# A change to a kernel

A Trainium2 kernel in Tile for eight cores. Each change is traced through the code before it is run; then its result is given, and at the end why.

## The inputs

From the reference program:

~~~python
D_MODEL = 1024
BATCH = 1
SEQ = 256
DEPTH = 2
CTX_LEN = 256
GRID_W = 64
FN_GROUPS = 4
FN_GROUP_DIM = 128
FN_WIDTH = FN_GROUPS * FN_GROUP_DIM
DA_HEADS = 4
DA_HEAD_DIM = 64
DA_V_DIM = 2 * DA_HEAD_DIM
DA_QK_WIDTH = DA_HEADS * 2 * DA_HEAD_DIM
DA_V_WIDTH = DA_HEADS * DA_V_DIM
DA_Q_BLOCK = 128
NA_HEADS = 8
NA_HEAD_DIM = 64
NA_WIDTH = NA_HEADS * NA_HEAD_DIM
NA_ROWS = 8
NA_COLS = 16
NA_Q_BLOCK_W = 16
NA_K_BLOCK_W = 32
ROPE_THETA = 10000.0
ROPE_AXIS_DIM = DA_HEAD_DIM // 2
N_BRANCH = 3
PROJ_SPLITS = (
    FN_WIDTH,
    FN_WIDTH + DA_QK_WIDTH,
    FN_WIDTH + 2 * DA_QK_WIDTH,
    FN_WIDTH + 2 * DA_QK_WIDTH + DA_V_WIDTH,
    FN_WIDTH + 2 * DA_QK_WIDTH + DA_V_WIDTH + NA_WIDTH,
    FN_WIDTH + 2 * DA_QK_WIDTH + DA_V_WIDTH + 2 * NA_WIDTH,
    FN_WIDTH + 2 * DA_QK_WIDTH + DA_V_WIDTH + 3 * NA_WIDTH,
)
PROJ_WIDTH = PROJ_SPLITS[-1] + N_BRANCH * D_MODEL
D_FF = 2816
CONV_W = 3
N_MOD = 6
NORM_EPS = 1e-6
SUBLN_EPS = 1e-5
NEG_INF = -1e30
def setup_float32(seed: int = 0) -> dict:
    key = jax.random.key(0)
    ks = jax.random.split(key, 24)
    f32 = jnp.float32
    def nrm(k, shape, s):
        return s * jax.random.normal(k, shape, f32)
    L, D = DEPTH, D_MODEL
    return {
        "x": nrm(ks[0], (BATCH, SEQ, D), 1.0),
        "c": nrm(ks[1], (BATCH, D), 1.0),
        "ctx": nrm(ks[2], (BATCH, CTX_LEN, D), 1.0),
        "c_ctx": nrm(ks[3], (D,), 1.0),
        "w_ada": nrm(ks[4], (L, D, N_MOD * D), 0.5 * D ** -0.5),
        "b_ada": nrm(ks[5], (L, N_MOD * D), 0.02),
        "g_mix": 1.0 + nrm(ks[6], (L, D), 0.02),
        "g_ffn": 1.0 + nrm(ks[7], (L, D), 0.02),
        "w_in": nrm(ks[8], (L, D, PROJ_WIDTH), D ** -0.5),
        "b_gate": nrm(ks[9], (L, N_BRANCH * D), 0.02),
        "w_a": nrm(ks[10], (L, FN_WIDTH, D), FN_WIDTH ** -0.5),
        "lam": nrm(ks[11], (L, 4, DA_HEAD_DIM), 0.1),
        "subln_g": 1.0 + nrm(ks[12], (L, DA_V_DIM), 0.02),
        "w_b": nrm(ks[13], (L, DA_V_WIDTH, D), DA_V_WIDTH ** -0.5),
        "rpb": nrm(ks[14], (L, NA_HEADS, 2 * NA_ROWS - 1, 2 * NA_COLS - 1), 0.1),
        "w_c": nrm(ks[15], (L, NA_WIDTH, D), NA_WIDTH ** -0.5),
        "w_out": nrm(ks[16], (L, D, D), D ** -0.5),
        "w_up": nrm(ks[17], (L, D, 2 * D_FF), D ** -0.5),
        "conv_w": nrm(ks[18], (L, CONV_W, 2 * D_FF), CONV_W ** -0.5),
        "conv_b": nrm(ks[19], (L, 2 * D_FF), 0.02),
        "w_down": nrm(ks[20], (L, D_FF, D), D_FF ** -0.5),
        "g_final": 1.0 + nrm(ks[21], (D,), 0.02),
    }
def setup_float32(seed=0):
    import zlib
    import numpy as np
    out = dict(_drawn_inputs(seed))
    spreads = {}
    factors = {'g_mix': 8.0,
     'g_ffn': 6.693,
     'b_gate': 8.0,
     'lam': 3.766,
     'subln_g': 8.0,
     'rpb': 8.0,
     'conv_b': 7.135,
     'g_final': 2.749}
    for name, (base, spread) in spreads.items():
        noise = np.random.default_rng([zlib.crc32(name.encode()), seed]).standard_normal(out[name].shape)
        drawn = base * np.exp(spread * noise) if base else spread * noise
        out[name] = __import__('jax').numpy.asarray(drawn.astype(out[name].dtype))
    for name, factor in factors.items():
        out[name] = (out[name] * factor).astype(out[name].dtype)
    return out
def setup_inputs():
    return {k: jnp.asarray(v).astype(jnp.bfloat16) for k, v in setup_float32(0).items()}
~~~

## The kernel

This version passes the check below. Parts that the changes do not touch are left out, as marked.

~~~python
import math
from contextlib import ExitStack
import ml_dtypes
import numpy as np
import concourse.bass as bass
import concourse.tile as tile
from concourse import mybir
F32 = mybir.dt.float32
F16 = mybir.dt.float16
BF16 = mybir.dt.bfloat16
I32 = mybir.dt.int32
ACT = mybir.ActivationFunctionType
ALU = mybir.AluOpType
AX = mybir.AxisListType
GROUPS = [list(range(8))]
D = 1024
FF = 2816
FFC = FF // 8
# ... lines 19 to 25 stand in the diff
    def __init__(self, sch, key, fn, args, kw, xch=None):
        self.key, self.fn, self.args, self.kw, self.xch = key, fn, args, kw, xch
        if xch is not None:
            self.w, self.r, self.dur = [xch[0].tensor.name], [xch[1].tensor.name], xch[2]
            return
        a = [v for v in list(args) + list(kw.values()) if isinstance(v, bass.AP)]
        o = a[0]
        self.w = [o.tensor.name]
        self.r = [v.tensor.name for v in a[1:]]
        if "accum_out" in kw:
            self.w.append(kw["accum_out"].tensor.name)
        if "bias" in kw and isinstance(kw["bias"], bass.AP):
            self.r.append(kw["bias"].tensor.name)
# ... lines 39 to 41 left out
        psum = any(v in sch.psum for v in self.w + self.r)
# ... lines 43 to 48 left out
        elif key == "S":
            self.dur = (200 + n) / 1200.0
        else:
# ... lines 52 to 61 left out
            elif not psum and (nm in ("tensor_copy", "tensor_scalar") or nm == "tensor_tensor" and all(v.dtype in (F16, BF16) for v in a)):
                acc = 2
            self.dur = ((120 if psum else 60) + m / acc) / 960.0
class Alt:
    def __init__(self, *ops):
        self.ops = ops
class Proxy:
    def __init__(self, sch, key, eng):
        self._s, self._k, self._e = sch, key, eng
    def __getattr__(self, nm):
# ... lines 72 to 78 stand in the diff
        self.free = {"T": 0.0, "S": 1.5, "V": 0.5, "X": 0.0, "P": 0.0}
        self.ready, self.use, self.psum, self.slots, self.first = {}, {}, {}, {}, {}
        self.dma_t = 1.5
        self.q = []
        self.log = []
        self.ll = []
        self.streams = []
        self.cnt = {}
    def dma(self, o, cost):
        self.ready[o.tensor.name] = (self.dma_t + 4.0, "D")
    def load(self, o, cost, lk):
# ... lines 90 to 93 left out
        q.append((s, cost))
        self.dma_t = s
        self.ll.append((o.tensor.name, s, cost))
        self.ready[o.tensor.name] = (s + cost + 2.4, "D")
# ... lines 98 to 103 left out
    def spawn(self, g, prio):
        self.streams.append([g, prio, None, False])
    def adv(self, st):
        while True:
            if st[2] is None:
                self.moved = True
                try:
                    st[2] = next(st[0])
                except StopIteration:
                    st[3] = True
# ... lines 114 to 120 stand in the diff
                return False
            st[2] = None
    def est(self, op):
        k = op.key
        t = self.free[k]
        for n in op.r:
            if n in self.ready:
# ... lines 128 to 134 left out
    def go(self):
        while True:
# ... lines 137 to 139 left out
            while i < len(self.streams):
                st = self.streams[i]
                i += 1
                if st[3] or not self.adv(st):
                    continue
                if isinstance(st[2], Alt):
                    op = min(st[2].ops, key=lambda o: self.est(o) + o.dur)
                else:
                    op = st[2]
                t = self.est(op)
                c = t + self.BIAS * st[1]
                if best is None or c < best[0]:
                    best = (c, t, st, op)
# ... lines 153 to 159 left out
            _, t, st, op = best
# ... lines 161 to 166 left out
            st[2] = None
# ... lines 168 to 199 left out
def _tables():
# ... lines 201 to 209 left out
        for tt in range(2):
# ... lines 211 to 227 left out
    c0 = np.clip(c - 8, 0, 48)
# ... lines 229 to 239 left out
def kernel(tc: tile.TileContext, ins: dict, outs: list) -> None:
    nc = tc.nc
    T, SY = nc.tensor, nc.sync
# ... lines 243 to 255 left out
    cpool = es.enter_context(tc.sbuf_pool(name="consts", bufs=1))
    wpool = es.enter_context(tc.sbuf_pool(name="weights", bufs=1))
    apool = es.enter_context(tc.sbuf_pool(name="acts", bufs=1))
# ... lines 259 to 265 left out
    sch = Sched()
    raw_v, raw_s, raw_t = nc.vector, nc.scalar, nc.tensor
    V, S, T = Proxy(sch, "V", nc.vector), Proxy(sch, "S", nc.scalar), Proxy(sch, "T", nc.tensor)
    live = {k: 0 for k in pools}
    def palloc(shape, dt, tag, name="p"):
        pool, n = pools[tag]
        yield lambda: live[tag] < n
        live[tag] += 1
        t = pool.tile(shape, dt, name=name, tag=tag)
        sch.psum[t.name] = tag
        sch.bind(tag, n, t.name)
        return t
    def pfree(*ts):
        for t in ts:
            tag = sch.psum[t.name]
            live[tag] -= 1
            sch.slots[tag].append(sch.use.get(t.name, 0.0))
    def wt(shape, dt, name, bufs=2):
        return work.tile(shape, dt, name=name, tag=name, bufs=bufs)
    loads = []
    look = [2]
    def load(o, i, cost=1.456):
# ... lines 288 to 294 left out
        sch.load(o, cost, lk)
# ... lines 296 to 302 left out
    def cp(o, i, sc=None):
        if sc is None:
            return Alt(S.copy(o, i), V.tensor_copy(o, i))
        return Alt(S.mul(o, i, sc), V.tensor_scalar(o, i, sc, None, op0=ALU.mult))
# ... lines 307 to 313 left out
    cst = cpool.tile([16, 128], BF16, name="cst")
    raw_s.dma_start(out=cst[0:8, :], in_=ins["c"][0].rearrange("(k p) -> k p", p=128))
    raw_s.dma_start(out=cst[8:16, :], in_=ins["c_ctx"].rearrange("(k p) -> k p", p=128))
    tb = cpool.tile([128, 384], BF16, name="tb")
    raw_s.dma_start(out=tb[:], in_=d_tb[:, :])
    identb, antib, okm, negm = tb[:, 0:128], tb[:, 128:256], tb[:, 256:320], tb[:, 320:384]
    stga = cpool.tile([128, 128], BF16, name="stga")
# ... lines 321 to 323 left out
    xin = cpool.tile([32, 2, D], BF16, name="xin")
    nc.gpsimd.dma_start(out=xin[:, 1, :], in_=ins["ctx"][0])
    nc.gpsimd.dma_start(out=xin[:, 0, :], in_=ins["x"][0])
    for t_, v_ in ((cst, 3.0), (tb, 3.3), (stga, 7.0), (xin, 7.3)):
        sch.ready[t_.name] = (v_, "D")
    onesb = cpool.tile([128, 128], BF16, name="onesb")
    raw_v.memset(onesb[:], 1.0 / D)
    onesf = cpool.tile([1, 160], F32, name="onesf")
    raw_v.memset(onesf[:, 0:32], 1.0)
    raw_v.memset(onesf[:, 32:160], 1e-6)
    junkr = onesb[:].unsqueeze(1).broadcast_to([128, 4, 128])
    def idle(n):
        if live["mm"] >= NMM:
            return
        t_ = pmm.tile([128, 4, 128], F32, name="jk", tag="mm")
        for _ in range(n):
            raw_t.matmul(t_[:], onesb[:], junkr, start=True, stop=True)
            sch.log.append(("T", sch.free["T"], 0.263, "jk", "idle"))
# ... lines 342 to 347 stand in the diff
    win = ins["w_in"]
    rpb = ins["rpb"][:, :, :, :].rearrange("l h a b -> (l h a b)")
    cw = ins["conv_w"].rearrange("l w (a n) -> (l w a) n", a=2)
    cb = ins["conv_b"].rearrange("l (a n) -> (l a) n", a=2)
    wa0 = wpool.tile([128, 8, 256], BF16, name="wa0", tag="ada")
    load(wa0[:], wada[0, :, bass.ds(pid * 256, 256)].rearrange("(k p) c -> p k c", p=128))
    t16 = cpool.tile([128, 512], F16, name="t16")
    ident16, perm16, cdsd = t16[:, 0:128], t16[:, 128:256], t16[:, 256:512]
    tf = cpool.tile([128, 640], F32, name="tf")
    identf, ropeC, ropeS = tf[:, 0:128], tf[:, 128:384], tf[:, 384:640]
    rq = cpool.tile([128, 256], F32, name="rq")
    ropeQC, ropeQS = rq[:, 0:128], rq[:, 128:256]
    halft = cpool.tile([128, 2, 2, 128], F16, name="halft")
    lamt = cpool.tile([128, 512], BF16, name="lamt")
    biasR = [cpool.tile([128, 2, 4, 64], BF16, name=f"bias{l}") for l in range(2)]
    biasT = [cpool.tile([128, 2, 4, 64], BF16, name=f"biasm{l}") for l in range(2)]
# ... lines 364 to 367 left out
    def sdma(o, i, cost=0.05):
# ... lines 369 to 373 left out
        return Op(sch, "P", do, (), {}, xch=(o, o, cost))
# ... lines 375 to 380 left out
    def smalls():
        yield need("a00")
# ... lines 383 to 386 left out
        for l in range(2):
            yield sdma(stg[8 + 3 * l:11 + 3 * l, :],
                       ins["b_gate"][l].rearrange("(j c) -> j c", c=D)[:, bass.ds(gpid * 128, 128)])
# ... lines 390 to 392 left out
        for t in range(3):
            w_ = FT[t]
# ... lines 395 to 401 left out
    def load_win(l):
# ... lines 403 to 405 left out
        for nm, off in order:
            if nm in ("bv", "cv"):
                t_ = vv[:, :, 0 if nm == "bv" else 1, :]
            else:
                tt = wpool.tile([128, 8, 128], BF16, name=f"w{nm}{l}", tag=f"w{nm}")
# ... lines 411 to 418 left out
    def load_rest(l):
# ... lines 420 to 431 left out
        for ab in range(2):
            load_k(w["up"][:, ab], ins["w_up"][l, :, bass.ds(pid * FFC + ab * FF, FFC)], 2.0, 2 + 2 * l)
        w["down"] = wpool.tile([128, 3, D], BF16, name=f"wdown{l}")
# ... lines 435 to 437 left out
        if l == 0:
            w["ada_1"] = wpool.tile([128, 8, 768], BF16, name="wa1", tag="ada")
# ... lines 440 to 447 left out
    flags = {}
    def need(*ks):
        return lambda: all(k in flags for k in ks)
    RC = -5.0 / 16.0
    def rsq(x, y, tmp, tm2):
        yield V.tensor_scalar(y.bitcast(I32), x.bitcast(I32), -0.5, 1597463007.0, op0=ALU.mult, op1=ALU.add)
        yield V.tensor_tensor(tmp, y, y, ALU.mult)
        yield V.tensor_tensor(tmp, tmp, x, ALU.mult)
        yield V.scalar_tensor_tensor(tm2, tmp, -21.0 / 5.0, tmp, op0=ALU.add, op1=ALU.mult)
        yield V.scalar_tensor_tensor(tm2, tm2, 7.0, tmp, op0=ALU.add, op1=ALU.mult)
        yield V.scalar_tensor_tensor(y, tm2, -7.0, y, op0=ALU.add, op1=ALU.mult)
    def exchange(dst, src, mode, pat, stream, cost=1.456):
        def do():
            with tc.collective(replica_groups=GROUPS, shared_outs=[dst], sems=1, stream=stream) as cc:
                (recv,) = cc.sems
                inc = cc.remote_dma_broadcast_einops(dst, src, remote_sem=recv, **{mode: pat})
                cc.wait_inc(recv, inc, acquire=[dst])
        return Op(sch, "X", do, (), {}, xch=(dst, src, cost))
    def ada(w, nt, boff, name):
        ps = yield from palloc([128, nt, 4], F32, "sm", "adap")
        for i in range(nt):
            for k in range(8):
                yield T.matmul(ps[:, i, :], w[:, k, i * 128:(i + 1) * 128], cs[:, :, k], start=(k == 0), stop=(k == 7))
        mine = cpool.tile([128, nt, 2], F32, name=f"mine_{name}")
        hi = cpool.tile([128, nt, 2], F32, name=f"hi_{name}")
        yield V.tensor_copy(hi[:], ps[:, :, 0:2])
        op = V.tensor_tensor(mine[:], hi[:], ps[:, :, 2:4], ALU.add)
        if name == "0a":
            op.cap = first_inst
        yield op
        if name == "0a":
            after(loads[3], first_inst[0])
        pfree(ps)
# ... lines 481 to 486 stand in the diff
        g = cpool.tile([128, 8, 2], F32, name=name)
        yield V.scalar_tensor_tensor(g[:], scv, 1.0, bc(vecg[:, goff:goff + 8], [128, 8, 2], 2), op0=ALU.add, op1=ALU.mult)
        return g
    def ssq_mm(ps, sq):
        yield T.matmul(ps[:], onesf[:, 32:160], onesf[:, 0:32], start=True, stop=False)
        for k in range(8):
            yield T.matmul(ps[:], onesb[:], sq[:, k, :], start=False, stop=(k == 7))
    def rsq_of(ps, st):
        y = wt([128, 32], F32, f"rs{st}")
        t1 = wt([128, 32], F32, f"rt{st}")
        t2 = wt([128, 32], F32, f"ru{st}")
        yield from rsq(ps[:], y[:], t1[:], t2[:])
        pfree(ps)
# ... lines 500 to 502 left out
    for s in (1, 0):
        hT[s] = apool.tile([128, 8, 32], F32, name=f"h{s}")
        hn[s] = apool.tile([128, 8, 32], F32, name=f"hn{s}")
    vec = cpool.tile([128, 192], F32, name="vec")
    vecg = cpool.tile([128, 136], F32, name="vecg")
    cs = cpool.tile([128, 4, 8], F16, name="cs")
    bgh = cpool.tile([128, 6], F32, name="bgh")
    lams = [cpool.tile([128, 1], F32, name=f"lam{l}") for l in range(2)]
    sgs = [cpool.tile([128, 1], F32, name=f"sg{l}") for l in range(2)]
    def acc(tiles):
        return lambda k, sl=slice(0, 256): tiles[k // 4][:, k % 4, sl]
    def gather_half(a, name, s, hh):
        full = apool.tile([128, 4, 256], F16, name=f"af{hh}_{name}", tag="af", bufs=6)
        yield exchange(full[:], a[:], "repeat", "R p k t -> S p k (R t)", "cx"[1 - s] + "ab"[hh], 0.75)
        return full
    def mod_gather(t, y, shv, name, s):
        tiles = []
        for hh in range(2):
            ks = slice(4 * hh, 4 * hh + 4)
            if y is not None:
                yield V.tensor_tensor(t[:, ks, :], t[:, ks, :], bc(y, [128, 4, 32], 1), ALU.mult)
            a = apool.tile([128, 4, 32], F16, name=f"a{hh}_{name}", tag=f"a{s}{hh}", bufs=2)
            op = V.tensor_tensor(a[:], t[:, ks, :], bc(shv[:, ks], [128, 4, 32], 2), ALU.add)
            if name in ("f0", "f1") and hh == 1:
                op.cap = gate_inst if name == "f0" else second_inst
            yield op
            if name in ("f0", "f1") and hh == 1:
                after(loads[6 if name == "f0" else 5], op.cap[0])
            tiles.append((yield from gather_half(a, name, s, hh)))
        return acc(tiles)
    def half_gt(v, name):
        g = cpool.tile([128, 8, 2], F32, name=name)
        yield V.tensor_scalar(g[:], v, 0.5, None, op0=ALU.mult)
        return g[:]
    def start_ada():
        ctp = yield from palloc([128, 128], BF16, "sm", "ctp")
        yield T.transpose(ctp[:, 0:16], cst[:], identb[0:16, 0:16])
        cf = cpool.tile([128, 16], F32, name="cf")
        yield V.tensor_scalar(cf[:], ctp[:, 0:16], 0.5, None, op0=ALU.mult)
        pfree(ctp)
        th = cpool.tile([128, 16], F32, name="th")
        yield S.activation(th[:], cf[:], ACT.Tanh)
        yield V.scalar_tensor_tensor(th[:], th[:], 1.0, cf[:], op0=ALU.add, op1=ALU.mult)
        yield V.tensor_copy(cs[:, 0:2, :].rearrange("p v k -> p (v k)"), th[:])
        yield V.tensor_tensor(cs[:, 2:4, :].rearrange("p v k -> p (v k)"), th[:], cs[:, 0:2, :].rearrange("p v k -> p (v k)"), ALU.subtract)
        m0a = yield from ada(wa0, 2, 0, "0a")
        mods[0]["sh1"] = m0a[:, 0:8, :]
        mods[0]["G1"] = (yield from gscale(m0a[:, 8:16, :], 96, "G1_0"))[:]
        flags["mod1_0"] = 1
        for s in (1, 0):
            yield need(f"hn{s}")
            t = wt([128, 8, 32], F32, f"nt{s}", 1)
            yield V.tensor_tensor(t[:], hn[s][:], bc(mods[0]["G1"][:, :, s], [128, 8, 32], 2), ALU.mult)
            flags[f"a{s}0"] = yield from mod_gather(t, None, mods[0]["sh1"][:, :, s], f"f{s}", s)
    def start_vec():
        vp = yield from palloc([128, 128], BF16, "sm", "vp")
        yield T.transpose(vp[:], stga[:], identb)
# ... lines 560 to 565 stand in the diff
            yield T.transpose(hp[:, k, :], xin[:, s, k * 128:(k + 1) * 128], identb[0:32, 0:32])
        yield V.tensor_copy(hT[s][:], hp[:])
        sq = wt([128, 8, 32], BF16, f"sqs{s}")
        yield S.activation(sq[:], hp[:], ACT.Square)
        pfree(hp)
        ps = yield from palloc([128, 32], F32, "mm", "ssq")
        yield from ssq_mm(ps, sq)
        y = yield from rsq_of(ps, f"s{s}")
        yield V.tensor_tensor(hn[s][:], hT[s][:], bc(y[:], [128, 8, 32], 1), ALU.mult)
        flags[f"hn{s}"] = 1
    def late_ada():
        yield need("kv00")
        m0b = yield from ada(Wt[0]["ada_b"], 4, 16, "0b")
        mods[0]["gt1h"] = yield from half_gt(m0b[:, 0:8, :], "gt1_0")
        flags["gt1_0"] = 1
        mods[0]["sh2"] = m0b[:, 8:16, :]
        mods[0]["G2"] = (yield from gscale(m0b[:, 16:24, :], 112, "G2_0"))[:]
        mods[0]["gt2h"] = yield from half_gt(m0b[:, 24:32, :], "gt2_0")
        flags["mod2_0"] = 1
        yield need("pay00")
        m1 = yield from ada(Wt[0]["ada_1"], 6, 48, "1")
        mods[1]["sh1"] = m1[:, 0:8, :]
        mods[1]["G1"] = (yield from gscale(m1[:, 8:16, :], 104, "G1_1"))[:]
        mods[1]["gt1h"] = yield from half_gt(m1[:, 16:24, :], "gt1_1")
        mods[1]["sh2"] = m1[:, 24:32, :]
        mods[1]["G2"] = (yield from gscale(m1[:, 32:40, :], 120, "G2_1"))[:]
        mods[1]["gt2h"] = yield from half_gt(m1[:, 40:48, :], "gt2_1")
        flags["mod_1"] = 1
    def mask_bias(l):
        b8 = biasR[l][:].rearrange("p j r c -> p (j r) c")
        m8 = biasT[l][:].rearrange("p j r c -> p (j r) c")
        yield V.tensor_tensor(m8, b8, bc(okm, [128, 8, 64], 1), ALU.mult)
        yield V.tensor_tensor(m8, m8, bc(negm, [128, 8, 64], 1), ALU.add)
        flags[f"bias{l}"] = 1
    def late_consts():
        yield need("q10", "smalls")
        vq = yield from palloc([128, 64], BF16, "sm", "vq")
        yield T.transpose(vq[:], stg[:], identb[0:64, 0:64])
        yield V.tensor_copy(vec[:, 128:192], vq[:])
        yield V.tensor_scalar(vecg[:, 128:136], vq[:, 0:8], RC, None, op0=ALU.mult)
        pfree(vq)
        yield V.tensor_scalar(bgh[:], vec[:, 136:142], 0.5, None, op0=ALU.mult)
        for l in range(2):
            li = 0.8 - 0.6 * math.exp(-0.3 * l)
            pr = wt([128, 2, 64], F32, "pr", 1)
            lv = lamt[:, l * 256:(l + 1) * 256].rearrange("p (a b d) -> p a b d", a=2, b=2)
            yield V.tensor_tensor(pr[:], lv[:, :, 0, :], lv[:, :, 1, :], ALU.mult)
            sm = wt([128, 2], F32, "lsm")
            yield V.reduce_sum(sm[:], pr[:], axis=AX.X)
            yield S.activation(sm[:], sm[:], ACT.Exp)
            yield V.tensor_tensor(lams[l][:], sm[:, 1:2], sm[:, 0:1], ALU.subtract)
            yield V.tensor_scalar(lams[l][:], lams[l][:], -li, None, op0=ALU.add)
            yield V.tensor_scalar(sgs[l][:], vec[:, 142 + l:143 + l], RC * (1.0 - li), None, op0=ALU.mult)
        flags["consts"] = 1
        yield need("bias0l")
        yield from mask_bias(0)
        yield need("x_ffn0")
        yield from mask_bias(1)
# ... lines 624 to 632 left out
        ps = yield from palloc([128, 256], F32, "mm")
# ... lines 634 to 636 left out
        ps = yield from palloc([128, 256], F32, "mm")
# ... lines 638 to 644 left out
        ps = yield from palloc([128, 2, 256], F32, "mm")
        for tt in range(2):
# ... lines 647 to 652 left out
    def rope(ps, n, C, Sn, o):
# ... lines 654 to 664 left out
        yield V.tensor_tensor(o, t1, t2, ALU.add)
    def proj_q(l, s, a):
        w = Wt[l]
        own = bass.ds(phalf, 128)
        if s == 1:
            qq = apool.tile([128, 2, 128], F16, name=f"qq{l}{s}")
            ps = yield from palloc([128, 2, 128], F32, "mm")
# ... lines 672 to 675 left out
            pfree(ps)
            flags[f"q{s}{l}"] = 1
            return qq[:, 0, :], qq[:, 1, :]
        qb = apool.tile([128, 128], F16, name=f"qb{l}{s}")
        qc = apool.tile([128, 128], F16, name=f"qc{l}{s}")
        ps = yield from palloc([128, 128], F32, "mm")
# ... lines 682 to 684 left out
        pc = yield from palloc([128, 128], F32, "mm")
# ... lines 686 to 688 left out
        pfree(pc)
        flags[f"q{s}{l}"] = 1
        return qb, qc
    def fourier(l, s, pay):
        yield need(f"q{s}{l}")
        a = flags[f"a{s}{l}"]
        w = Wt[l]
        ps = yield from palloc([128, 256], F32, "mm")
        yield from mmN(ps[:], lambda k: w["fa"][:, k, :], a)
        xt = wt([128, 256], F16, f"fxt{s}", 1)
        yield cp(xt[:], ps[:])
        pfree(ps)
        yt = wt([128, 2, 256], F16, f"fyt{s}", 1)
        p2 = yield from palloc([128, 2, 256], F32, "mm")
        for tt in range(2):
            yield T.matmul(p2[:, tt, :], xt[:, tt * 128:tt * 128 + 128], cdsd, start=True, stop=True)
        yield cp(yt[:], p2[:])
        pfree(p2)
        p3 = yield from palloc([128, 128], F32, "mm")
        i = 0
        for tt in range(2):
            for cs_ in range(2):
                yield T.matmul(p3[:], yt[:, tt, cs_ * 128:cs_ * 128 + 128], halft[:, tt, cs_, :], start=(i == 0), stop=(i == 3))
# ... lines 712 to 718 stand in the diff
        e = wt([128, nk], F16, f"e{tag}{nk}", 1)
        sm = wt([128, 1], F32, f"sm{tag}")
        yield S.activation(e[:], ps[:, 0:nk], ACT.Exp, bias=nm[:], accum_out=sm[:])
        r = wt([128, 1], F32, f"r{tag}")
        yield V.reciprocal(r[:], sm[:])
        return e, r
    def trans(e, nkt, tag, eng):
        pt = yield from palloc([128, nkt, 128], F16, "sm", "tp")
        for kt in range(nkt):
            yield T.transpose(pt[:, kt, :], e[:, kt * 128:kt * 128 + 128], ident16)
        et = wt([128, nkt, 128], F16, f"et{tag}", 1)
        yield cp(et[:], pt[:])
        pfree(pt)
        return et
    def att_map(l, s, br, m, q):
        nk = 512 if s == 0 else 256
        t0 = 0 if s == 0 else 2
        nkt = nk // 128
        u = f"{br}{m}{s}"
        if s == 0 and br == "c":
            yield need(f"bias{l}")
        ps = yield from palloc([128, 512], F32, "mm")
        qj = q[64 * m:64 * m + 64, :]
        kj = (kb if br == "b" else kc)[l][64 * m:64 * m + 64, :]
        if br == "b" and s == 0:
            yield T.matmul(ps[:], qj, kj, start=True, stop=True)
        elif s == 0:
            yield T.matmul(ps[:, 0:256], antib, biasT[l][:, m].rearrange("p r c -> p (r c)"), start=True, stop=False)
            yield T.matmul(ps[:, 0:256], qj, kj[:, 0:256], start=False, stop=True)
            yield T.matmul(ps[:, 256:512], qj, kj[:, 256:512], start=True, stop=True)
        else:
            yield T.matmul(ps[:, 0:256], qj, kj[:, 256:512], start=True, stop=True)
        e, r = yield from softmax_e(ps, nk, u)
        pfree(ps)
        if br == "b":
            flags[f"map{u}{l}"] = (e, r)
            return
        et = yield from trans(e, nkt, u, "S")
        yield need(f"kv1{l}")
        po2 = yield from palloc([128, 64], F32, "mm")
        for kt in range(nkt):
            yield T.matmul(po2[:], et[:, kt, :], vt[l][:, t0 + kt, 128 + 64 * m:192 + 64 * m], start=(kt == 0), stop=(kt == nkt - 1))
        oc = flags[f"oc{s}{l}"]
        yield cp(oc[:, 64 * m:64 * m + 64], po2[:], r[:])
        pfree(po2)
        flags[f"map{u}{l}"] = 1
    def att_b(l, s, pay):
# ... lines 766 to 769 left out
        yield need(f"mapb0{s}{l}", f"mapb1{s}{l}")
        es_ = [flags[f"mapb{m}{s}{l}"] for m in range(2)]
        c1 = wt([128, 1], F32, f"c1{u}")
        yield V.tensor_tensor(c1[:], es_[1][1][:], lams[l][:], ALU.mult)
        w0 = wt([128, nk], F16, f"w0{u}", 1)
        yield cp(w0[:], es_[0][0][:], es_[0][1][:])
        w1 = wt([128, nk], F16, f"w1{u}", 1)
        yield V.scalar_tensor_tensor(w1[:], es_[1][0][:], c1[:], w0[:], op0=ALU.mult, op1=ALU.add)
        wt_ = yield from trans(w1, nkt, f"b{u}", "S")
        yield need(f"kv1{l}")
        po = yield from palloc([128, 128], F32, "mm")
        for kt in range(nkt):
            yield T.matmul(po[:], wt_[:, kt, :], vt[l][:, t0 + kt, 0:128], start=(kt == 0), stop=(kt == nkt - 1))
        junk = wt([128, 128], F32, f"junk{u}", 1)
        ss = wt([128, 1], F32, f"ss{u}")
        yield S.activation(junk[:], po[:], ACT.Square, accum_out=ss[:])
        yield V.tensor_scalar(ss[:], ss[:], 1.0 / 128, 1e-5, op0=ALU.mult, op1=ALU.add)
        y = wt([128, 1], F32, f"sy{u}")
        t1 = wt([128, 1], F32, f"st{u}")
        t2 = wt([128, 1], F32, f"su{u}")
        yield from rsq(ss[:], y[:], t1[:], t2[:])
        ob = wt([128, 128], F16, f"ob{u}", 1)
        yield cp(ob[:], po[:], y[:])
        pfree(po)
        pt = yield from palloc([128, 128], F16, "sm", "tp")
        yield T.transpose(pt[:], ob[:], ident16)
        yield cp(pay[1][:], pt[:], sgs[l][:])
        pfree(pt)
    def att_c(l, s, pay):
        yield need(f"mapc0{s}{l}", f"mapc1{s}{l}")
        oc = flags[f"oc{s}{l}"]
        pt = yield from palloc([128, 128], F16, "sm", "tp")
# ... lines 802 to 808 stand in the diff
        gt = apool.tile([128, 3, 256], F32, name=f"gate{l}{s}", tag="gate", bufs=2)
        for j in range(3):
            ps = yield from palloc([128, 256], F32, "mm")
            yield from mmN(ps[:], lambda k: Wt[l]["g"][:, j, k, :], a)
            yield S.activation(gt[:, j, :], ps[:], ACT.Tanh, scale=0.5, bias=bgh[:, 3 * l + j:3 * l + j + 1])
            pfree(ps)
        flags[f"gate{s}{l}"] = gt
    def a2a_half(s, src, name, hh):
# ... lines 817 to 825 stand in the diff
            ks = slice(4 * hh, 4 * hh + 4)
            yield T.matmul(ps[:], identf, hT[s][:, ks, :].rearrange("p k t -> p (k t)"), start=True, stop=False)
            pss.append(ps)
        for hh in range(2):
            ps = pss[hh]
            ks = slice(4 * hh, 4 * hh + 4)
            pv = ps[:].rearrange("p (k t) -> p k t", t=32)
            for r in range(8):
                yield T.matmul(ps[:], ident16, recs[hh][:, r].rearrange("p k t -> p (k t)"), start=False, stop=(r == 7))
            yield S.activation(sq[:, ks, :], pv, ACT.Square)
            yield V.tensor_tensor(t[:, ks, :], pv, bc(Gv[:, ks], [128, 4, 32], 2), ALU.mult)
        return pss, sq, t
# ... lines 838 to 840 left out
    def merge_branch(l, s, b, pay):
        full = apool.tile([128, 8, 128], F16, name=f"payf{b}{l}{s}", tag=f"payf{s}", bufs=3)
        yield exchange(full[:], pay[:], "repeat", "R p t -> S p R t", "cx"[1 - s] + "ab"[b % 2], 0.75)
        yield need(f"gate{s}{l}")
        gt = flags[f"gate{s}{l}"]
        ps = yield from palloc([128, 256], F32, "mm")
        for g in range(4):
            yield T.matmul(ps[:], Wt[l]["abc"][:, b, g, :], full[:, 2 * g:2 * g + 2, :], start=(g == 0), stop=(g == 3))
        t_ = wt([128, 256], F16, f"mt{b}{s}", 1)
        yield V.scalar_tensor_tensor(t_[:], gt[:, b, :], 1.0, ps[:], op0=ALU.add, op1=ALU.mult)
        pfree(ps)
        flags[f"mb{b}{s}{l}"] = t_
    def merge_out(l, s, name):
        yield need(f"mb0{s}{l}", f"mb2{s}{l}")
        acc_ = flags[f"mb0{s}{l}"]
        yield V.tensor_tensor(acc_[:], acc_[:], flags[f"mb2{s}{l}"][:], ALU.add)
        yield need(f"mb1{s}{l}", "gt1_0" if l == 0 else "mod_1")
        w = Wt[l]
        mg = wt([128, 256], F16, f"mg{s}", 1)
        yield V.tensor_tensor(mg[:], acc_[:], flags[f"mb1{s}{l}"][:], ALU.add)
        recs = []
        for hh in range(2):
            src = apool.tile([128, 8, 4, 32], F16, name=f"src{hh}_{name}", tag="src", bufs=4)
            for j in range(4):
                ps = yield from palloc([128, 256], F32, "mm")
                jj = 4 * hh + j
                yield T.matmul(ps[:], w["out"][:, jj * 128:jj * 128 + 128], mg[:], start=True, stop=True)
                yield evac_scaled(j, src[:, :, j, :], ps[:], mods[l]["gt1h"][:, jj, s:s + 1])
                pfree(ps)
            recs.append((yield from a2a_half(s, src, name, hh)))
        return recs
    def ffn(l, s, f, name):
        w = Wt[l]
        us = []
        def up(t, ab):
            n = FT[t]
            ps = yield from palloc([128, 256], F32, "mm")
            for k in range(8):
                yield T.matmul(ps[0:n, :], w["up"][:, ab, k, t * 128:t * 128 + n], f(k), start=(k == 0), stop=(k == 7))
            return ps
        def conv(t, ab, ps):
# ... lines 882 to 898 stand in the diff
        for t in range(2):
# ... lines 900 to 907 stand in the diff
        yield need("mod2_0" if l == 0 else "mod_1")
        pre = []
        def dmm(ps, j, t):
            n = FT[t]
            return T.matmul(ps[:], w["down"][0:n, t, j * 128:j * 128 + 128], us[t][0:n, :], start=(t == 0), stop=(t == 2))
        if s == 0:
            for j in range(3):
                ps = yield from palloc([128, 256], F32, "mm")
# ... lines 916 to 923 stand in the diff
            for j in range(4 * hh, 4 * hh + 4):
                if j < len(pre):
                    ps = pre[j]
                    yield dmm(ps, j, 2)
                else:
                    ps = yield from palloc([128, 256], F32, "mm")
                    for t in range(3):
                        yield dmm(ps, j, t)
                yield evac_scaled(j, src[:, :, j - 4 * hh, :], ps[:], mods[l]["gt2h"][:, j, s:s + 1])
                pfree(ps)
            recs.append((yield from a2a_half(s, src, name, hh)))
        return recs
    def post(s, recs, name, Gk, shk, l, key):
        yield need(key)
        ps, sq, t = yield from a2a_h(s, recs, mods[l][Gk][:, :, s])
        p2 = yield from palloc([128, 32], F32, "sm", "ssq")
        yield from ssq_mm(p2, sq)
        y = yield from rsq_of(p2, f"s{s}")
        for hh in range(2):
            yield S.copy(hT[s][:, 4 * hh:4 * hh + 4, :].rearrange("p k t -> p (k t)"), ps[hh][:])
            pfree(ps[hh])
        return (yield from mod_gather(t, y[:], mods[l][shk][:, :, s], "n" + name, s))
    def sub(g):
        sch.spawn(g, sch.cur_prio)
    def mixer(l, s):
        a = flags[f"a{s}{l}"]
# ... lines 950 to 983 stand in the diff
        for k in range(8):
# ... lines 985 to 1008 stand in the diff
    sch.spawn(start_ada(), 0)
# ... lines 1010 to 1020 stand in the diff
~~~

## The check

Each version is built for the chip and then run in the instruction-level simulator with its race detector on. The run must end, and the outputs must be finite and agree with the reference within bounds. A version can fail by a data race, a semaphore race, a deadlock, NaN or inf, wrong values, a read of memory that it has not written, or a refusal by the build. The simulator fills memory that was never written with NaN and refuses most reads of bytes that still belong to an earlier tile. Tile gives a tile its slot at its first write; tiles of one tag take their slots in the order in which the code first writes them, while other ready work may be reordered; a deadlock over slots is found when the kernel is built.

## Change 1, to the kernel above

~~~diff
--- before.py
+++ after.py
@@ -19,7 +19,13 @@
 FT = (128, 128, 96)
 OFF_FA, OFF_BQ, OFF_BK, OFF_BV, OFF_CQ, OFF_CK, OFF_CV, OFF_G = (
     0, 512, 1024, 1536, 2048, 2560, 3072, 3584)
-LOOK = 2
+PR = {
+    "gate10": 0.08, "gate00": 0.2, "gate01": 0.08, "four10": 0, "four00": 0.1, "four01": 0.02,
+    "mapb10": 0, "mapc10": 0, "mapb00": 0.02, "mapc00": 0.02, "mapb01": 0.0, "mapc01": 0,
+    "mb10": 0.05, "mb00": 0.05, "mb01": 0.8, "merge10": 0.05, "merge00": 0.0, "merge01": 0.2,
+    "ffn10": 0.1, "ffn00": 0.02, "ffn01": 0.3, "post11": 0.02, "post01": 0, "ada": 0.06,
+    "consts": 0.04, "kv00": 0.2, "kv10": 0,
+}
 NMM = 5
 class Op:
     cap = None
@@ -72,7 +78,7 @@
         fn = getattr(self._e, nm)
         return lambda *a, **k: Op(self._s, self._k, fn, a, k)
 class Sched:
-    BIAS = 0.02
+    BIAS = 1.0
     FILL = 0.8
     idle = None
     def __init__(self):
@@ -114,7 +120,7 @@
                     return False
             if isinstance(st[2], (Op, Alt)):
                 return True
-            if isinstance(st[2], int):
+            if isinstance(st[2], (int, float)):
                 st[1], st[2] = st[2], None
                 continue
             if not st[2]():
@@ -342,6 +348,13 @@
         sch.bind("mm", NMM, t_.name)
         sch.slots["mm"].append(sch.free["T"] + n * 0.3)
     sch.idle = idle
+    edge = []
+    for s_ in range(2):
+        lt_ = cpool.tile([128, 256], F16, name=f"lt{s_}")
+        rt_ = cpool.tile([128, 256], F16, name=f"rt{s_}")
+        raw_v.memset(lt_[:, 0:1], 0.0)
+        raw_v.memset(rt_[:, 255:256], 0.0)
+        edge.append((lt_, rt_))
     stg = cpool.tile([64, 128], BF16, name="stg")
     raw_v.memset(stg[:], 0.0)
     wada = ins["w_ada"]
@@ -481,6 +494,7 @@
         m = cpool.tile([128, 8, nt * 2], F32, name=f"mod_{name}")
         yield exchange(m[:], mine[:].rearrange("p i v -> p (i v)"), "repeat", "R p f -> S p R f", "m", 0.05)
         mv = m[:].rearrange("p r (i v) -> p (r i) v", v=2)
+        yield need("vec")
         yield V.tensor_tensor(mv, mv, bc(vec[:, boff:boff + 8 * nt], [128, 8 * nt, 2], 2), ALU.add)
         return mv
     def gscale(scv, goff, name):
@@ -560,6 +574,7 @@
         yield V.tensor_copy(vec[:, 0:128], vp[:])
         yield V.tensor_scalar(vecg[:, 96:128], vp[:, 96:128], RC, None, op0=ALU.mult)
         pfree(vp)
+        flags["vec"] = 1
     def start_h(s):
         hp = yield from palloc([128, 8, 32], BF16, "mm", "hp")
         for k in range(8):
@@ -712,7 +727,7 @@
                 i += 1
         yield cp(pay[0][:], p3[:])
         pfree(p3)
-        sch.spawn(merge_branch(l, s, 0, pay[0]), s)
+        sch.spawn(merge_branch(l, s, 0, pay[0]), PR[f"mb{s}{l}"])
     def softmax_e(ps, nk, tag):
         nm = wt([128, 1], F32, f"nm{tag}")
         yield V.reduce_max(nm[:], ps[:, 0:nk], axis=AX.X, negate=True)
@@ -802,7 +817,7 @@
         yield T.transpose(pt[:], oc[:], ident16)
         yield cp(pay[2][:], pt[:])
         pfree(pt)
-        sch.spawn(merge_branch(l, s, 2, pay[2]), s)
+        sch.spawn(merge_branch(l, s, 2, pay[2]), PR[f"mb{s}{l}"])
     def gates(l, s):
         yield need(f"q{s}{l}", "consts")
         a = flags[f"a{s}{l}"]
@@ -817,9 +832,9 @@
         rec = apool.tile([128, 8, 4, 32], F16, name=f"rec{hh}_{name}", tag="rec", bufs=4)
         yield exchange(rec[:], src[:], "rearrange", "R p S k t -> S p R k t", "cx"[1 - s] + "ab"[hh], 0.75)
         return rec
-    def a2a_h(s, recs, Gv):
+    def a2a_h(s, recs, Gv, fin_=False):
         sq = wt([128, 8, 32], BF16, f"sqs{s}")
-        t = wt([128, 8, 32], F32, f"nt{s}", 1)
+        t = wt([128, 8, 32], F16, "ntf", 1) if fin_ else wt([128, 8, 32], F32, f"nt{s}", 1)
         pss = []
         for hh in range(2):
             ps = yield from palloc([128, 128], F32, "hs" if s == 0 and hh == 0 else "mm", "hs")
@@ -882,17 +897,31 @@
             n = FT[t]
             ci = 144 + 12 * t + l * 6 + ab
             bi = 180 + 4 * t + l * 2 + ab
-            o = wt([128, 256], F32, f"cv{ab}{s}", 2 - s)
-            yield S.activation(o[0:n, :], ps[0:n, :], ACT.Identity, scale=vec[0:n, ci + 2:ci + 3], bias=vec[0:n, bi:bi + 1])
-            yield V.scalar_tensor_tensor(o[0:n, 1:256], ps[0:n, 0:255], vec[0:n, ci:ci + 1], o[0:n, 1:256], op0=ALU.mult, op1=ALU.add)
-            yield V.scalar_tensor_tensor(o[0:n, 0:255], ps[0:n, 1:256], vec[0:n, ci + 4:ci + 5], o[0:n, 0:255], op0=ALU.mult, op1=ALU.add)
+            c0, c1, c2 = (vec[0:n, ci + 2 * z:ci + 2 * z + 1] for z in range(3))
+            cbias = vec[0:n, bi:bi + 1]
+            o = wt([128, 256], F16 if ab else F32, f"cv{ab}{s}", 2 - s)
+            yield S.activation(o[0:n, :], ps[0:n, :], ACT.Identity, scale=c1, bias=cbias)
+            if ab == 0 or t == 2:
+                yield V.scalar_tensor_tensor(o[0:n, 1:256], ps[0:n, 0:255], c0, o[0:n, 1:256], op0=ALU.mult, op1=ALU.add)
+                yield V.scalar_tensor_tensor(o[0:n, 0:255], ps[0:n, 1:256], c2, o[0:n, 0:255], op0=ALU.mult, op1=ALU.add)
+                pfree(ps)
+                return o
+            lt, rt = edge[s]
+            yield S.mul(lt[0:n, 1:256], ps[0:n, 0:255], c0)
+            yield S.mul(rt[0:n, 0:255], ps[0:n, 1:256], c2)
             pfree(ps)
+            yield V.tensor_tensor(o[0:n, :], o[0:n, :], lt[0:n, :], ALU.add)
+            yield V.tensor_tensor(o[0:n, :], o[0:n, :], rt[0:n, :], ALU.add)
             return o
-        def glu(t, oa, ob_):
+        def glu_a(t, oa):
             n = FT[t]
-            tt = wt([128, 256], F32, f"silt{s}", 1)
-            yield S.activation(tt[0:n, :], oa[0:n, :], ACT.Tanh, scale=0.5)
-            yield V.scalar_tensor_tensor(tt[0:n, :], tt[0:n, :], 1.0, oa[0:n, :], op0=ALU.add, op1=ALU.mult)
+            th_ = wt([128, 256], F32, f"silt{s}", 1)
+            yield S.activation(th_[0:n, :], oa[0:n, :], ACT.Tanh, scale=0.5)
+            tt = wt([128, 256], F16, f"silh{s}", 1)
+            yield V.scalar_tensor_tensor(tt[0:n, :], th_[0:n, :], 1.0, oa[0:n, :], op0=ALU.add, op1=ALU.mult)
+            return tt
+        def glu_b(t, tt, ob_):
+            n = FT[t]
             u = wt([128, 256], F16, f"u{t}{s}", 1)
             yield V.tensor_tensor(u[0:n, :], tt[0:n, :], ob_[0:n, :], ALU.mult)
             us.append(u)
@@ -900,8 +929,9 @@
             pa = yield from up(t, 0)
             oa = yield from conv(t, 0, pa)
             pb = yield from up(t, 1)
+            tt = yield from glu_a(t, oa)
             ob_ = yield from conv(t, 1, pb)
-            yield from glu(t, oa, ob_)
+            yield from glu_b(t, tt, ob_)
         pa = yield from up(2, 0)
         oa = yield from conv(2, 0, pa)
         pb = yield from up(2, 1)
@@ -916,8 +946,9 @@
                 for t in range(2):
                     yield dmm(ps, j, t)
                 pre.append(ps)
+        tt = yield from glu_a(2, oa)
         ob_ = yield from conv(2, 1, pb)
-        yield from glu(2, oa, ob_)
+        yield from glu_b(2, tt, ob_)
         recs = []
         for hh in range(2):
             src = apool.tile([128, 8, 4, 32], F16, name=f"src{hh}_{name}", tag="src", bufs=4)
@@ -950,34 +981,38 @@
         yield from proj_kv(l, s, a)
         qb, qc = yield from proj_q(l, s, a)
         pay = [apool.tile([128, 128], F16, name=f"pay{b}{l}{s}") for b in range(3)]
-        hi = 1 - s if l == 0 else 0
-        sch.spawn(gates(l, s), 4 + hi)
-        sch.spawn(fourier(l, s, pay), 2 + hi)
+        z = f"{s}{l}"
+        sch.spawn(gates(l, s), PR["gate" + z])
+        sch.spawn(fourier(l, s, pay), PR["four" + z])
         yield need("consts", f"k1{l}")
         flags[f"oc{s}{l}"] = wt([128, 128], F16, f"oc{s}", 1)
         for br, q in (("b", qb), ("c", qc)):
             for m in range(2):
-                sch.spawn(att_map(l, s, br, m, q), hi)
-        sch.spawn(att_c(l, s, pay), hi)
+                sch.spawn(att_map(l, s, br, m, q), PR[f"map{br}" + z])
+        sch.spawn(att_c(l, s, pay), PR["mapc" + z])
+        yield PR["mapb" + z]
         yield from att_b(l, s, pay)
-        sch.spawn(merge_branch(l, s, 1, pay[1]), s)
+        sch.spawn(merge_branch(l, s, 1, pay[1]), PR["mb" + z])
         flags[f"pay{s}{l}"] = 1
-        yield s
+        yield PR["merge" + z]
         recs = yield from merge_out(l, s, f"m{s}{l}")
         f = yield from post(s, recs, f"m{s}{l}", "G2", "sh2", l, "mod2_0" if l == 0 else "mod_1")
+        yield PR["ffn" + z]
         return (yield from ffn(l, s, f, f"d{s}{l}"))
     def stream_c():
         yield need("a10")
         src = yield from mixer(0, 1)
+        yield PR["post11"]
         flags["a11"] = yield from post(1, src, "d10", "G1", "sh1", 1, "mod_1")
         yield from proj_kv(1, 1, flags["a11"])
     def stream_x():
         yield need("a00")
         src = yield from mixer(0, 0)
         flags["x_ffn0"] = 1
+        yield PR["post01"]
         flags["a01"] = yield from post(0, src, "d00", "G1", "sh1", 1, "mod_1")
         src = yield from mixer(1, 0)
-        r, sq, t = yield from a2a_h(0, src, vecg[:, 128:136])
+        r, sq, t = yield from a2a_h(0, src, vecg[:, 128:136], True)
         pfree(*r)
         ps = yield from palloc([32, 1], F32, "sm", "ssq")
         yield T.matmul(ps[:], onesf[:, 0:32], onesf[:, 32:33], start=True, stop=False)
@@ -985,24 +1020,24 @@
             yield T.matmul(ps[:], sq[:, k, :], onesb[:, 0:1], start=False, stop=(k == 7))
         pts = []
         for hh in range(2):
-            pt = yield from palloc([32, 512], F32, "mm")
+            pt = yield from palloc([32, 512], F16, "mm")
             for k in range(4):
-                yield T.transpose(pt[:, k * 128:k * 128 + 128], t[:, hh * 4 + k, :], identf)
+                yield T.transpose(pt[:, k * 128:k * 128 + 128], t[:, hh * 4 + k, :], ident16)
             pts.append(pt)
         y = wt([32, 1], F32, "fy")
         t1 = wt([32, 1], F32, "ft1")
         t2 = wt([32, 1], F32, "ft2")
         yield from rsq(ps[:], y[:], t1[:], t2[:])
-        fin = apool.tile([32, D], BF16, name="fin")
         fins = []
         for hh in range(2):
+            fin = apool.tile([32, 512], BF16, name=f"fin{hh}")
             if hh == 0:
-                yield S.mul(fin[:, 0:512], pts[0][:], y[:])
+                yield S.mul(fin[:], pts[0][:], y[:])
             else:
-                yield V.tensor_scalar(fin[:, 512:1024], pts[1][:], y[:], None, op0=ALU.mult)
+                yield V.tensor_scalar(fin[:], pts[1][:], y[:], None, op0=ALU.mult)
             pfree(pts[hh])
             finf = wpool.tile([32, 8, 512], BF16, name=f"finf{hh}", tag=("ada", "wup0")[hh])
-            yield exchange(finf[:], fin[:, 512 * hh:512 * hh + 512], "repeat", "R p f -> S p R f", "xc"[hh], 0.73)
+            yield exchange(finf[:], fin[:], "repeat", "R p f -> S p R f", "xc"[hh], 0.73)
             fins.append(finf)
         for hh in range(2):
             SY.dma_start(out=out[0, :, 512 * hh:512 * hh + 512].rearrange("(r t) c -> t r c", t=32), in_=fins[hh][:])
@@ -1010,11 +1045,11 @@
     sch.spawn(start_vec(), 1)
     sch.spawn(start_h(1), 1)
     sch.spawn(start_h(0), 2)
-    sch.spawn(late_ada(), 3)
+    sch.spawn(late_ada(), PR["ada"])
     sch.spawn(smalls(), 0)
-    sch.spawn(late_consts(), 2)
-    sch.spawn(stream_x(), 1)
-    sch.spawn(stream_c(), 0)
+    sch.spawn(late_consts(), PR["consts"])
+    sch.spawn(stream_x(), PR["kv00"])
+    sch.spawn(stream_c(), PR["kv10"])
     sch.go()
     ms_.__exit__(None, None, None)
     es.close()
~~~

### Trace

1. Hunks in order.
- `LOOK` goes, the table `PR` comes; `BIAS` 0.02 becomes 1.0; `adv` takes int or float as a priority.
- `edge`: four F16 [128,256] tiles, `lt0`, `rt0`, `lt1`, `rt1`, in `cpool`, one column of each memset.
- `ada` waits on flag `vec`, which `start_vec` sets.
- Spawn priorities come from `PR` in `fourier`, `att_c`, `mixer`, both streams and the final spawns.
- `a2a_h` gets `fin_`: F16 tile, tag `ntf`.
- `conv` and `glu`: `cv1{s}` becomes F16, taps through `lt`/`rt`, `glu` split in two with a new tag `silh{s}`.
- The tail: F16 transposes with `ident16`, and `fin0`/`fin1` in place of one `fin`.

2. Names and keys. `mixer` runs for (s,l) = (1,0), (0,0), (0,1), so z is 10, 00, 01. `gate`, `four`, `mapb`, `mapc`, `mb`, `merge` and `ffn` each have those three keys. `post11`, `post01`, `ada`, `consts`, `kv00` and `kv10` exist too. `LOOK` is read in no printed line, and the lookahead is `look = [2]`; left-out lines cannot be checked. A yielded 0 is not `None`, so `st[2]` holds it. It is not an Op, and `isinstance(st[2], (int, float))` stores it and clears. A yielded 0.08 would have been called as a function before; the widened test covers it.

3. New priorities change the order in which generators emit. Can a reader be emitted before its writer?
- `vec[:, 0:128]` and `vecg[:, 96:128]`: written in `start_vec`, at priority 1, which now costs a whole unit, while `start_ada` is at 0. The read `bc(vec[:, boff:...])` follows `yield need("vec")`, and the flag is set after both writes. `gscale` reads `vecg` only after `ada` returns. The highest `boff` range is 48+48 = 96, inside 128.
- `vec[:, 128:192]`, `bgh`, `lams`, `sgs`, `vecg[:, 128:136]`: written before `flags["consts"] = 1`. `gates` waits on `consts`; `mixer` waits on it before `att_b`, hence before `conv` and the final `a2a_h`.
- `mods`: `merge_out` waits on `gt1_0` or `mod_1`, `post` on its key, and the down projection on `mod2_0` or `mod_1` before it uses `gt2h`.
- `hn`: `need(f"hn{s}")`. Keys and values from context: `k1{l}` and `kv1{l}`. `biasT`: `need(f"bias{l}")`.
The body of `proj_kv` and the loads of `biasR[1]` are left out, so their writers' order is not traced.

4. Can the generators lock on PSUM, with `NMM` = 5? The largest holder is `ffn` for s = 0: `pb` plus three in `pre`, four in all. `a2a_h` for s = 1 holds two. A mixed state: x holds `pb` and two `pre`, c holds one `hs`, one short user holds the fifth. Short users (`gates`, `merge_branch`, `fourier`, `att_map`) take the bank after their `need` and free it without asking for another `mm`. The freed bank gives x four, enough to reach `conv(2, 1, pb)`, or c two, enough to go on through `sm`. Waiting with `pb` on `mod2_0` is safe because `late_ada` allocates only `sm`. No cycle.

5. Shared tags between streams, whose relative lead can now change.
- `rec`, 4 slots: a stream reads its two in `a2a_h` before writing two more, so at most 2+2 live.
- `src`, 4 slots: read by the exchange emitted right after.
- `af`, 6 slots: does a late `gates` keep an old pair live? `merge_branch` waits on `gate{s}{l}`, and `merge_out` on all three branches, so the pair has been read before the next gather; 2+2 live.
- `gate`, 2 slots: the third gate tile belongs to (0,1), after (0,0) has merged.
- `ada` and `wup0`: `finf0` follows `mod_1`, hence `wa1`. `finf1` follows x's layer 1, which needs `kv11`, which stream c emits after its `ffn`. Both weights have had their last reader.

6. `after(loads[5], ...)` and `after(loads[6], ...)` tie loads to ops `f1` and `f0`. Could `start_h(0)`, now at cost +2.0, let stream c put load-dependent vector work ahead of `f0`? Stream c starts only after `a10` is flagged, and its operations are estimated behind the exchange of `f1`. `start_h(0)` has its input at 7.3, so its biased cost starts near 9.3, while `start_ada` is still behind the `m` exchange. The estimates favour `f0` first; the hidden parts of `est` and `go` keep this from being a proof. It is the weakest point so far.

7. `edge`. Memsets write `lt[:, 0:1]` and `rt[:, 255:256]`; `S.mul` writes `lt[0:n, 1:256]` and `rt[0:n, 0:255]`. Every column 0..255 is written before `V.tensor_tensor` reads `lt[0:n, :]`. The path runs for ab = 1, t = 0 and 1, so n = 128 and no partition is missed. The two tiles per name differ by `s_`, as `hT` and `sgs` keep two live tiles by name in one-buffer pools. The second trip overwrites `lt` after the first trip's add; tile tracking orders the write after that read, and nothing overwrites the zero columns.

8. Conv arithmetic. Old offsets were ci, ci+2, ci+4; the new generator gives ci+2z for z = 0, 1, 2. Output column j gets c1·u[j] + c0·u[j-1] + c2·u[j+1], with zeros at the ends. Same sum. `S.mul` with a [P,1] operand is the form `cp` uses; it reads PSUM and writes SBUF, legal on that engine. An F16 start one element in is 2 bytes, and the Trainium skill's SBUF page asks only a multiple of the element size. `pfree(ps)` follows both reads on either path. For t = 2 the F16 accumulator is written by `scalar_tensor_tensor` with one PSUM input, as allowed.

9. `glu` split. For s = 1, `cv0` has one slot: `oa` of t = 0 is read by `glu_a`, emitted before `conv(1, 0, ...)`. `silt` is read by the next instruction and `silh` by `glu_b`, both before the next t. At t = 2 `glu_a` comes after the `pre` matmuls, which use only `us[0]` and `us[1]`; `us[2]` is appended before `dmm(ps, j, 2)`. F16 range: activations of order 10, products already stored F16 in `u`.

10. Tail. `ntf` is F16; `T.transpose(pt[...], t[:, k, :], ident16)` has matching F16 input, identity and output, which the skill's PSUM page requires since transposes write the input dtype. That page warns about 2-byte transposes with odd counts or steps: here 128 elements at byte offsets 0, 256, 512, 768, unit step, so each pair is an aligned word. Size 1024 bytes, under one bank. Nothing accumulates there, so cleared bits do not matter. Both readers are ScalarE and VectorE, which may read any dtype. `t` is the residual times g_final times 5/16: hundreds at most, far from 65504, and F16 rounding is finer than the bf16 output.

11. `fin0` and `fin1` are [32,512], each fully written before its exchange; pattern and `finf` [32,8,512] fit. Per-partition growth: 4×512 for `edge`, 2×512 `silh`, 512 `ntf`, less 3×512 from `cv1`: 2048 bytes, with `fin` unchanged at 2048. Small; no total can be formed.

12. Weighing. No certain fault stands. The riskiest new access is the read of `lt`/`rt` over full width, closed by the two memsets together with the `S.mul` ranges. The riskiest order is the `vec` read under the new priorities, closed by `yield need("vec")`. What remains is hidden scheduler code against the back edges of `after`, which could only deadlock, and the writers' order that step 3 did not trace. The forecast is a pass.

Verdict before the run: it passes the check (chance of passing: 83 in 100).

### Result

The version passed the check.

## Why change 1 passed

A near version read memory that it had not written, or went out of bounds:

~~~text
concourse.bass_interp.WorkerFailure: Worker process crashed during simulation: 1 (exit code 1), 2 (exit code 1), 3 (exit code 1), 5 (exit code 1), 6 (exit code 1), 8 (exit code 1)
Worker 1 raised RuntimeError: Attempt to read data for sbuf tensor vecg_267 (id: 56) accessed memory that's uninitialized
(The other workers' errors are in this exception's `raised`, and on stderr.)
~~~

From that version to this one (the hunks that bear on the fault; 8 others are left out):

~~~diff
--- before.py
+++ after.py
@@ -21,9 +21,9 @@
     0, 512, 1024, 1536, 2048, 2560, 3072, 3584)
 PR = {
-    "gate10": 0.08, "gate00": 0.2, "gate01": 0.08, "four10": 0.15, "four00": 0.06, "four01": 0.05,
+    "gate10": 0.08, "gate00": 0.2, "gate01": 0.08, "four10": 0, "four00": 0.1, "four01": 0.02,
     "mapb10": 0, "mapc10": 0, "mapb00": 0.02, "mapc00": 0.02, "mapb01": 0.0, "mapc01": 0,
-    "mb10": 0.05, "mb00": 0.05, "mb01": 0.02, "merge10": 0.05, "merge00": 0.0, "merge01": 0.5,
-    "ffn10": 0.15, "ffn00": 0, "ffn01": 0, "post11": 0.02, "post01": 0.0, "ada": 0.06,
-    "consts": 0.04, "kv00": 0, "kv10": 0.02,
+    "mb10": 0.05, "mb00": 0.05, "mb01": 0.8, "merge10": 0.05, "merge00": 0.0, "merge01": 0.2,
+    "ffn10": 0.1, "ffn00": 0.02, "ffn01": 0.3, "post11": 0.02, "post01": 0, "ada": 0.06,
+    "consts": 0.04, "kv00": 0.2, "kv10": 0,
 }
 NMM = 5
@@ -495,4 +495,5 @@
         yield exchange(m[:], mine[:].rearrange("p i v -> p (i v)"), "repeat", "R p f -> S p R f", "m", 0.05)
         mv = m[:].rearrange("p r (i v) -> p (r i) v", v=2)
+        yield need("vec")
         yield V.tensor_tensor(mv, mv, bc(vec[:, boff:boff + 8 * nt], [128, 8 * nt, 2], 2), ALU.add)
         return mv
@@ -574,4 +575,5 @@
         yield V.tensor_scalar(vecg[:, 96:128], vp[:, 96:128], RC, None, op0=ALU.mult)
         pfree(vp)
+        flags["vec"] = 1
     def start_h(s):
         hp = yield from palloc([128, 8, 32], BF16, "mm", "hp")
~~~

The place most easily broken is the order in which the generators emit their instructions. `vec[:, 0:128]` and `vecg[:, 96:128]` are written only in `start_vec`, and `ada` and `gscale` read them from other streams. With `BIAS = 1.0` the stream's priority 1 costs a whole unit against 0 for `start_ada`, so the priority can outweigh the estimates.

`yield need("vec")` in `ada` stands before the read `bc(vec[:, boff:boff + 8 * nt], ...)`, and `flags["vec"] = 1` comes after both writes and `pfree(vp)`. `gscale` reads `vecg` only after `ada` has returned, so the one gate covers both tiles.

The near version lacks both lines. Its message, "sbuf tensor vecg_267 ... uninitialized", names `vecg`; in the printed code the first reader of columns 96 to 128 is `gscale` for `G1_0`, emitted before `start_vec` wrote them. The message names no pair. `PR` differs between the two versions too, but the entries that changed belong to work that first waits for `a00` or `a10`, which are flagged after that `gscale`. A run with the gate alone was not made.

The rule comes from the code and the message: a dependency is tracked only on a writer emitted before the reader. The kernel before the change had no gate; there `BIAS = 0.02` kept the priority term small, and since that kernel passes, `start_vec` must have been emitted ahead.

On a chip. No chip run of this version is shown, and a pass in the simulator leaves that open.

The trace in hindsight. The forecast was right. Step 3 decided it: it placed the risk at `vec` and `vecg` and closed both with `need("vec")` and the return of `ada`. Its recount holds: 48+48 = 96, inside 128. The pass settles the doubt left in step 6 about `after` for this schedule, and the unseen writers of step 3. Steps 3 and 6 rested partly on left-out lines, and step 6 on a guess about the estimates; step 4's PSUM argument covered chosen states and not all.

To carry over. When a change alters the priorities by which generators emit instructions, check for every tile read in one stream and written in another that a flag set after the last write is awaited before the first read.
